# A change to a kernel

A Trainium2 kernel in Tile for eight cores. Each change is traced through the code before it is run; then its result is given, and at the end why.

## The inputs

From the reference program:

~~~python
D_MODEL = 1024
BATCH = 1
SEQ = 512
DEPTH = 2
CHUNK = 64
D_FF = 2816
SSD_WIDTH = D_MODEL // 2
SSD_HEAD_DIM = 64
SSD_HEADS = SSD_WIDTH // SSD_HEAD_DIM
SSD_GROUPS = 2
SSD_STATE = 64
SSD_CONV = 4
SSD_CONV_DIM = SSD_WIDTH + 2 * SSD_GROUPS * SSD_STATE
HG_WIDTH = D_MODEL - SSD_WIDTH
HG_HEADS = 8
HG_VAL_HEAD = HG_WIDTH // HG_HEADS
HG_KEY_HEAD = 64
HG_KEY_DIM = HG_HEADS * HG_KEY_HEAD
HG_CHUNK = 16
D_MIX = SSD_WIDTH + HG_WIDTH
D_PROJ = SSD_WIDTH + SSD_CONV_DIM + SSD_HEADS + 2 * HG_KEY_DIM + 2 * HG_WIDTH
NORM_EPS = 1e-6
kernel_name = "hymba_ssd_hgrn2_macaron_trunk"
_drawn_inputs = setup_float32
def setup_float32(seed: int = 0) -> dict:
    key = jax.random.key(0)
    ks = jax.random.split(key, 24)
    f32 = jnp.float32
    def nrm(k, shape, fan_in):
        return jax.random.normal(k, shape, f32) * (fan_in ** -0.5)
    def gain(k, shape):
        return 1.0 + 0.05 * jax.random.normal(k, shape, f32)
    u = jax.random.uniform(ks[11], (DEPTH, SSD_HEADS), f32)
    dt0 = jnp.exp(u * (jnp.log(0.1) - jnp.log(0.001)) + jnp.log(0.001))
    dt_bias = dt0 + jnp.log(-jnp.expm1(-dt0))
    return {
        "x": jax.random.normal(ks[0], (BATCH, SEQ, D_MODEL), f32),
        "ffn1_norm": gain(ks[1], (DEPTH, D_MODEL)),
        "ffn1_w_gate": nrm(ks[2], (DEPTH, D_MODEL, D_FF), D_MODEL),
        "ffn1_w_up": nrm(ks[3], (DEPTH, D_MODEL, D_FF), D_MODEL),
        "ffn1_w_down": nrm(ks[4], (DEPTH, D_FF, D_MODEL), D_FF),
        "mix_norm": gain(ks[5], (DEPTH, D_MODEL)),
        "w_in": nrm(ks[6], (DEPTH, D_MODEL, D_PROJ), D_MODEL),
        "ssd_conv_w": nrm(ks[7], (DEPTH, SSD_CONV, SSD_CONV_DIM), SSD_CONV),
        "ssd_conv_b": 0.02 * jax.random.normal(ks[8], (DEPTH, SSD_CONV_DIM), f32),
        "ssd_dt_bias": dt_bias,
        "ssd_a_log": jnp.log(jax.random.uniform(ks[9], (DEPTH, SSD_HEADS), f32, 1.0, 16.0)),
        "ssd_d": gain(ks[10], (DEPTH, SSD_HEADS)),
        "ssd_norm_w": gain(ks[12], (DEPTH, SSD_WIDTH)),
        "hg_lb_logits": 0.5 * jax.random.normal(ks[13], (DEPTH, HG_KEY_DIM), f32),
        "hg_norm_w": gain(ks[14], (DEPTH, HG_VAL_HEAD)),
        "w_out": nrm(ks[15], (DEPTH, D_MIX, D_MODEL), D_MIX),
        "ffn2_norm": gain(ks[16], (DEPTH, D_MODEL)),
        "ffn2_w_gate": nrm(ks[17], (DEPTH, D_MODEL, D_FF), D_MODEL),
        "ffn2_w_up": nrm(ks[18], (DEPTH, D_MODEL, D_FF), D_MODEL),
        "ffn2_w_down": nrm(ks[19], (DEPTH, D_FF, D_MODEL), D_FF),
        "final_norm": gain(ks[20], (D_MODEL,)),
    }
def setup_float32(seed=0):
    import zlib
    import numpy as np
    out = dict(_drawn_inputs(seed))
    spreads = {}
    factors = {'ssd_conv_b': 2.851}
    for name, (base, spread) in spreads.items():
        noise = np.random.default_rng([zlib.crc32(name.encode()), seed]).standard_normal(out[name].shape)
        drawn = base * np.exp(spread * noise) if base else spread * noise
        out[name] = __import__('jax').numpy.asarray(drawn.astype(out[name].dtype))
    for name, factor in factors.items():
        out[name] = (out[name] * factor).astype(out[name].dtype)
    return out
def setup_inputs():
    return {k: jnp.asarray(v).astype(jnp.bfloat16) for k, v in setup_float32(0).items()}
~~~

## The kernel

This version passes the check below.

~~~python
import numpy as np
import ml_dtypes
import concourse.bass as bass
from concourse import mybir
BF = mybir.dt.bfloat16
F32 = mybir.dt.float32
ACTF = mybir.ActivationFunctionType
ALU = mybir.AluOpType
EPS = 1e-6
SHARD = ("core_a", "core_b", "hbm")
NH = 2
HT = 512 // NH
TS = HT // 8
NB = HT // 128
FT = [(0, 128), (128, 128), (256, 96)]
C_HALF, C_TRI, C_STR, C_NEG, C_M16, C_NORM, C_CHK, C_ROWB = (0, 128, 256, 384, 512, 640, 704, 712)
C_N = 840
R_TA, R_TB, R_LB, R_YN, R_N = 0, 8, 16, 18, 34
def input_shard_spec():
    return {
        "ffn1_w_gate": (None, None, SHARD),
        "ffn1_w_up": (None, None, SHARD),
        "ffn1_w_down": (None, SHARD, None),
        "ffn2_w_gate": (None, None, SHARD),
        "ffn2_w_up": (None, None, SHARD),
        "ffn2_w_down": (None, SHARD, None),
    }
def _consts():
    c = np.zeros((128, C_N), np.float32)
    i = np.arange(128)
    c[:, C_HALF:C_HALF + 128] = 0.5 * np.eye(128)
    c[:, C_TRI:C_TRI + 128] = i[:, None] <= i[None, :]
    c[:, C_STR:C_STR + 128] = i[:, None] > i[None, :]
    c[:, C_NEG:C_NEG + 128] = -29952.0 * (i[:, None] > i[None, :])
    c[:, C_M16:C_M16 + 128] = (i[:, None] <= i[None, :]) & (i[:, None] // 16 == i[None, :] // 16)
    c[:64, C_NORM:C_NORM + 64] = 1.0 / 64
    c[64:, C_NORM:C_NORM + 64] = 1.0 / 256
    c[:, C_CHK:C_CHK + 8] = i[:, None] // 16 == np.arange(8)[None, :]
    c[[R_TB + 3, R_TB + 7], C_ROWB + 64:C_ROWB + 128] = 1.0
    return c.astype(ml_dtypes.bfloat16)
BIAS = {"F": 0.0, "M": 150.0, "T": 400.0, "U": 400.0}
class Op:
    def __init__(self, eng, fn, reads, writes, dur, lag=130):
        keys = lambda aps: {(ap.tensor.name, q) for ap in aps for q in range(ap.start_partition() // 64, (ap.start_partition() + ap.shape[0] + 63) // 64)}
        self.eng, self.fn, self.dur, self.lag = eng, fn, dur, 200 if eng == "P" else lag
        self.reads, self.writes = keys(reads), keys(writes)
class Lazy:
    def __init__(self, eng, name):
        self._eng, self._name = eng, name
    def __getattr__(self, meth):
        real, name = getattr(self._eng, meth), self._name
        def make(*a, **k):
            aps = [x for x in list(a) + list(k.values()) if isinstance(x, bass.AP)]
            n = 1
            for d in aps[0].shape[1:]:
                n *= d
            wide = n
            for x in aps[1:]:
                if "scan" in meth:
                    wide = 2 * n
            if name == "P":
                dur = max(16, 0.51 * n) * (4 if aps[-1].dtype == F32 else 1)
            elif name == "A":
                dur = 60 + 0.85 * n
            elif name == "G":
                dur = 60 + (0.87 if meth in ("memset", "tensor_copy") else 2.2) * n
            else:
                dur = 67 + (0.52 if meth == "tensor_scalar" else 1.04) * wide
            return Op(name, lambda: real(*a, **k), aps[1:] + ([aps[0]] if meth == "copy_predicated" else []), aps[:1], dur)
        return make
def kernel(tc, ins, outs):
    nc = tc.nc
    out = outs[0]
    V, A, P, SP, G = nc.vector, nc.scalar, nc.tensor, nc.sync, nc.gpsimd
    act = A.activation
    mm = P.matmul
    pid = nc.partition_id()
    grp = pid // 4
    groups = [list(range(8))]
    with tc.sbuf_pool(name="w", bufs=1) as wp, tc.sbuf_pool(name="k", bufs=2) as kp, \
            tc.psum_pool(name="ps", bufs=1) as pp:
        cst = wp.tile([128, C_N], BF, name="cst")
        rows = wp.tile([56, 128], BF, name="rows")
        rowb = wp.tile([R_N, 128], BF, name="rowb")
        xrow = wp.tile([64, 1024], BF, name="xrow")
        scb = wp.tile([128, 3, 2], BF, name="scb")
        identt = wp.tile([128, 128], BF, name="identt")
        ones1kt = wp.tile([128, 128], BF, name="ones1kt")
        onest = wp.tile([128, 64], BF, name="onest")
        onesf = wp.tile([128, 128], F32, name="onesf")
        epsc = wp.tile([128, 1], F32, name="epsc")
        ident, ones1k = identt[:], ones1kt[:]
        A.preload_act_table_set("natural_log_exp_and_others")
        cdram = nc.inline_tensor(_consts(), name="cst_tab")
        for h in range(NH):
            SP.dma_start(out=xrow[h * TS:(h + 1) * TS, :], in_=ins["x"][0, bass.ds(pid * TS + h * HT, TS), :])
        for n, nm in enumerate(("ffn1_norm", "mix_norm", "ffn2_norm")):
            A.dma_start(out=rows[n * 16:n * 16 + 16, :], in_=ins[nm][:, :].rearrange("l (k p) -> (l k) p", p=128))
        A.dma_start(out=rows[48:56, :], in_=ins["final_norm"][:].rearrange("(k p) -> k p", p=128))
        G.memset(identt[:], 0.0)
        G.affine_select(out=identt[:], in_=identt[:], compare_op=ALU.not_equal, fill=1.0, base=0,
                        pattern=[[-1, 128]], channel_multiplier=1)
        V.memset(ones1kt[:], 1.0 / 1024)
        V.memset(epsc[:], EPS)
        V.memset(onesf[:], 1.0)
        V.memset(onest[:], 1.0)
        brow = wp.tile([1, 2, 2, 128], BF, name="brow")
        oner = wp.tile([1, HT], BF, name="oner")
        V.memset(brow[:], 0.0)
        V.memset(oner[:], 1.0)
        Wgu, Wd, Wm, Wo = {}, {}, {}, {}
        todo = []
        pace = wp.tile([1, 4], BF, name="pace")
        def load(dst, src):
            todo.append((dst, src))
        def flush(n, gate=None):
            for _ in range(min(n, len(todo))):
                dst, src = todo.pop(0)
                if gate is not None:
                    SP.dma_start(out=pace[:], in_=gate)
                SP.dma_start(out=dst, in_=src)
        def load_ffn(l, n):
            g = wp.tile([128, 8, 704], BF, name=f"wgu{l}{n}")
            d = wp.tile([128, 3, 1024], BF, name=f"wd{l}{n}")
            wg = [ins[f"ffn{n}_w_{nm}"][l].rearrange("(k p) f -> p k f", p=128) for nm in ("gate", "up")]
            for j in range(2):
                for k in range(0, 8, 4):
                    load(g[:, k:k + 4, j * 352:j * 352 + 352], wg[j][:, k:k + 4, :])
            wd = ins[f"ffn{n}_w_down"]
            for k in range(2):
                load(d[:, k, :], wd[l, k * 128:k * 128 + 128, :])
            load(d[0:96, 2, :], wd[l, 256:352, :])
            Wgu[l, n], Wd[l, n] = g, d
        def load_mix(l):
            m = wp.tile([128, 8, 513], BF, name=f"wm{l}")
            w = ins["w_in"][l].rearrange("(k p) f -> p k f", p=128)
            cols = [(0, grp * 64 + 1024), (64, pid * 64 + 512), (128, grp * 64 + 1152), (192, pid * 64),
                    (256, pid * 64 + 2312), (320, pid * 64 + 1800), (384, pid * 64 + 2824), (448, pid * 64 + 1288)]
            for dst, src in cols:
                load(m[:, :, dst:dst + 64], w[:, :, bass.ds(src, 64)])
            load(m[:, :, 512:513], w[:, :, bass.ds(pid + 1280, 1)])
            Wm[l] = m
        def load_out(l):
            o = wp.tile([128, 8, 1024], BF, name=f"wo{l}", tag="wo")
            wo = ins["w_out"]
            for i, p0 in enumerate((64, 0)):
                w = wo[l, i * 512:i * 512 + 512, :].rearrange("(c p) n -> p c n", p=64)
                for c in range(0, 8, 4):
                    load(o[p0:p0 + 64, c:c + 4, :], w[:, c:c + 4, :])
            Wo[l] = o
        load_ffn(0, 1)
        flush(4)
        SP.dma_start(out=cst[:], in_=cdram[:, :])
        SP.dma_start(out=rowb[:], in_=cdram[0:R_N, C_ROWB:C_ROWB + 128])
        cw, cb = ins["ssd_conv_w"], ins["ssd_conv_b"]
        cwr = lambda s: cw[:, :, s].rearrange("l k c -> (l k) c")
        sB, sX, sC = bass.ds(grp * 64 + 512, 64), bass.ds(pid * 64, 64), bass.ds(grp * 64 + 640, 64)
        SP.dma_start(out=rowb[R_TA:R_TA + 8, 0:64], in_=cwr(sB))
        SP.dma_start(out=rowb[R_TA:R_TA + 8, 64:128], in_=cwr(sX))
        SP.dma_start(out=rowb[R_TB:R_TB + 8, 0:64], in_=cwr(sC))
        SP.dma_start(out=rowb[R_LB:R_LB + 2, 64:128], in_=ins["hg_lb_logits"][:, bass.ds(pid * 64, 64)])
        SP.dma_start(out=rowb[R_YN:R_YN + 16, 64:128], in_=ins["ssd_norm_w"][:, :].rearrange("l (c p) -> (l c) p", p=64))
        for l in range(2):
            SP.dma_start(out=rowb[R_YN + 8 * l:R_YN + 8 * l + 8, 0:64], in_=ins["hg_norm_w"][l:l + 1, :].to_broadcast([8, 64]))
        SP.dma_start(out=brow[0:1, :, 0, 0:64], in_=cb[:, sB].unsqueeze(0))
        SP.dma_start(out=brow[0:1, :, 0, 64:128], in_=cb[:, sX].unsqueeze(0))
        SP.dma_start(out=brow[0:1, :, 1, 0:64], in_=cb[:, sC].unsqueeze(0))
        for n, nm in enumerate(("ssd_a_log", "ssd_dt_bias", "ssd_d")):
            for l in range(2):
                SP.dma_start(out=scb[:, n, l:l + 1], in_=ins[nm][l:l + 1, bass.ds(pid, 1)].to_broadcast([128, 1]))
        load_mix(0)
        load_out(0)
        load_ffn(0, 2)
        load_ffn(1, 1)
        load_mix(1)
        half = cst[:, C_HALF:C_HALF + 128]
        tri = cst[:, C_TRI:C_TRI + 128]
        strict = cst[:, C_STR:C_STR + 128]
        negm = cst[:, C_NEG:C_NEG + 128]
        m16 = cst[:, C_M16:C_M16 + 128].bitcast(mybir.dt.uint16)
        chk = cst[:, C_CHK:C_CHK + 8]
        PB = {"F": 2, "M": 2, "B": 1}
        def psA(name, dt=F32, tag="M"):
            return pp.tile([128, 2, 256], dt, name=name, tag=tag, bufs=PB[tag])
        def psS(shape, name, dt=F32):
            return pp.tile(shape, dt, name=name, tag="S", bufs=2)
        def psR(shape, name, dt=F32):
            return pp.tile(shape, dt, name=name, tag="R", bufs=1)
        hrecv = [wp.tile([128, 8, 8, TS], BF, name=f"hrecv{h}") for h in range(NH)]
        precv = [wp.tile([128, 8, 8, TS], BF, name=f"precv{h}") for h in range(NH)]
        yrecv = [wp.tile([128, 8, TS], BF, name=f"yrecv{h}") for h in range(NH)]
        frecv = [wp.tile([128, 8, 256], BF, name=f"frecv{h}") for h in range(NH)]
        xT = [wp.tile([128, 8, TS], F32, name=f"xT{h}") for h in range(NH)]
        raw = [wp.tile([128, 2, 3 + 512], BF, name=f"raw{l}") for l in range(2)]
        SM = [wp.tile([128, NB, 128], BF, name=f"sm{i}") for i in range(NH)]
        for t in raw:
            G.memset(t[:, :, 0:3], 0.0)
        for t in SM:
            G.memset(t[:], 0.0)
        import contextlib
        stk = contextlib.ExitStack()
        stk.enter_context(tc.manual_schedule())
        shared = [t[:] for t in hrecv + precv + yrecv + frecv]
        with tc.collective(replica_groups=groups, shared_outs=shared, sems=2 + 4 * 3 * NH) as cc:
            nsem = [0]
            def exch_now(dst, src, **kw):
                s = cc.sems[nsem[0]]
                nsem[0] += 1
                inc = cc.remote_dma_broadcast_einops(dst, src, remote_sem=s, **kw)
                cc.wait_inc(s, inc, acquire=[dst])
            xps = psA("xps", BF)
            xp = xps[:].rearrange("p a b -> p (a b)").rearrange("p (k t) -> p k t", k=8)
            for k in range(8):
                P.transpose(xp[:, k, :], xrow[:, k * 128:(k + 1) * 128], ident[0:64, 0:64])
            for h in range(NH):
                V.tensor_copy(xT[h][:], xp[:, :, h * TS:(h + 1) * TS])
            tabp = psS([128, 56], "tabp", BF)
            tab = wp.tile([128, 56], F32, name="tab")
            P.transpose(tabp[:], rows[:], ident[0:56, 0:56])
            V.tensor_copy(tab[:], tabp[:])
            V, A, P, G = (Lazy(e, n) for e, n in ((nc.vector, "V"), (nc.scalar, "A"), (nc.tensor, "P"), (nc.gpsimd, "G")))
            act, mm = A.activation, P.matmul
            def exch(dst, src, **kw):
                return Op("G", lambda: exch_now(dst, src, **kw), [src], [dst], 100, 1300 if "rearrange" in kw and dst.shape[1] * dst.shape[2] <= 256 else 3400)
            def run(gen):
                for op in gen:
                    op.fn()
            def rsqrt_ms(dst, src, n0, n1):
                yield act(dst, src, ACTF.Ln, bias=epsc[n0:n1, 0:1])
                yield act(dst, dst, ACTF.Exp, scale=-0.5)
            def norm(h, widx, last=False):
                sq = kp.tile([128, 8, TS], BF, name="sq")
                yield act(sq[:], xT[h][:], ACTF.Square)
                xw = kp.tile([128, 8, TS], F32, name="xw")
                yield G.tensor_tensor(xw[:], xT[h][:], tab[:, widx * 8:widx * 8 + 8].unsqueeze(2).to_broadcast([128, 8, TS]), ALU.mult)
                st = psR([128, TS], "st")
                for k in range(8):
                    yield mm(st[:], lhsT=ones1k, rhs=sq[:, k, :], start=(k == 0), stop=(k == 7))
                rs = kp.tile([128, TS], F32, name="rs")
                yield from rsqrt_ms(rs[:], st[:], 0, 128)
                hs = kp.tile([128, 8, TS], BF, name="hs")
                yield V.tensor_tensor(hs[:], xw[:], rs[:].unsqueeze(1).to_broadcast([128, 8, TS]), ALU.mult)
                if not last:
                    yield exch(hrecv[h][:], hs[:], repeat="R p k t -> S p R k t")
                    return
                fo = kp.tile([128, 256], BF, name="fo")
                fp = psR([128, 1, 256], "fp", BF)
                for q in range(4):
                    for j in range(2):
                        yield P.transpose(fp[32 * q:32 * q + 32, 0, j * 128:j * 128 + 128], hs[:, 2 * q + j, :], ident,
                                    tile_position=(0, 32 * q))
                yield V.tensor_copy(fo[:], fp[:, 0, :])
                yield exch(frecv[h][:], fo[:], repeat="R p f -> S p R f")
                for q in range(4):
                    SP.dma_start(out=out[0, h * HT:(h + 1) * HT, q * 256:q * 256 + 256].rearrange("(r p) f -> p r f", p=TS),
                                 in_=frecv[h][32 * q:32 * q + 32])
            run(norm(0, 0))
            flush(3)
            run(norm(1, 0))
            flush(2)
            tb = wp.tile([128, R_N], F32, name="tb")
            diag = wp.tile([128, 2, 2, 4, 128], BF, name="diag")
            scf = wp.tile([128, 3, 2], F32, name="scf")
            acol = wp.tile([128, 2], F32, name="acol")
            diagD = wp.tile([128, 2, 64], BF, name="diagD")
            lbw = wp.tile([128, 8], F32, name="lbw")
            w = lambda i, n=1: lbw[64:128, i:i + n]
            lbc, lnoml = w(4), w(6)
            def setup_pe():
                V, A, P = nc.vector, nc.scalar, nc.tensor
                tbp = psS([128, R_N], "tbp", BF)
                P.transpose(tbp[:], rowb[:], ident[0:R_N, 0:R_N])
                V.tensor_copy(tb[:], tbp[:])
                for l in range(2):
                    for j in range(2):
                        for k in range(4):
                            c = (R_TA, R_TB)[j] + 4 * l + k
                            V.tensor_scalar(diag[:, l, j, k, :], ident, tb[:, c:c + 1], None, ALU.mult)
            def setup_act():
                V, act = nc.vector, nc.scalar.activation
                V.tensor_copy(scf[:], scb[:])
                act(acol[:], scf[:, 0, :], ACTF.Exp)
                V.tensor_scalar(acol[:], acol[:], -1.0, None, ALU.mult)
                V.memset(diagD[:], 0.0)
                for l in range(2):
                    V.tensor_scalar(diagD[64:128, l, :], ident[64:128, 64:128], scf[64:128, 2, l:l + 1], None, ALU.mult)
                L0, L1 = tb[64:128, R_LB:R_LB + 1], tb[64:128, R_LB + 1:R_LB + 2]
                V.tensor_tensor(w(0), L0, L1, ALU.max)
                V.tensor_tensor(w(1), L0, w(0), ALU.subtract)
                V.tensor_tensor(w(2), L1, w(0), ALU.subtract)
                act(w(1, 2), w(1, 2), ACTF.Exp)
                V.tensor_tensor(w(3), w(1), w(2), ALU.add)
                V.reciprocal(w(3), w(3))
                V.tensor_tensor(w(4), w(2), w(3), ALU.mult)
                V.tensor_tensor(w(5), w(1), w(3), ALU.mult)
                act(w(6), w(5), ACTF.Ln)
            def ffn(l, n, h):
                g, d = Wgu[l, n], Wd[l, n]
                hr = hrecv[h]
                a = kp.tile([128, 3, HT], BF, name="a")
                npace = 2 if (l, n, h) == (0, 1, 0) else 1
                def glu(fi, ps):
                    M = FT[fi][1]
                    e = kp.tile([128, HT], F32, name="e")
                    yield act(e[0:M], ps[0:M, 0, :], ACTF.Exp, scale=-1.0)
                    up = kp.tile([128, HT], BF, name="up")
                    yield act(up[0:M], ps[0:M, 1, :], ACTF.Copy)
                    gs = kp.tile([128, HT], F32, name="gs")
                    yield V.tensor_scalar(e[0:M], e[0:M], 1e18, None, ALU.min)
                    yield V.tensor_tensor(gs[0:M], up[0:M], ps[0:M, 0, :], ALU.mult)
                    yield act(e[0:M], e[0:M], ACTF.Ln, bias=1.0)
                    yield act(e[0:M], e[0:M], ACTF.Exp, scale=-1.0)
                    yield V.tensor_tensor(a[0:M, fi, :], gs[0:M], e[0:M], ALU.mult)
                    flush(npace, a[0:1, fi, 0:4])
                prev = None
                for fi, (f0, M) in enumerate(FT):
                    ps = psA("gu", tag="F")
                    for j in range(2):
                        for k in range(8):
                            yield mm(ps[0:M, j, :], lhsT=g[:, k, j * 352 + f0:j * 352 + f0 + M], rhs=hr[:, :, k, :],
                               start=(k == 0), stop=(k == 7))
                        if j == 0 and fi > 0:
                            yield from glu(fi - 1, prev)
                        if j == 1 and fi == 2:
                            yield from glu(fi, ps)
                    prev = ps
                snd = kp.tile([128, 8, 8, TS], BF, name="snd")
                dn = {}
                def down(q, fis):
                    if q not in dn:
                        dn[q] = psA("dn", tag="F")
                    for j in range(2):
                        dc = 2 * q + j
                        for fi in fis:
                            M = FT[fi][1]
                            yield mm(dn[q][:, j, :], lhsT=d[0:M, fi, dc * 128:dc * 128 + 128], rhs=a[0:M, fi, :],
                               start=(fi == 0 and j == 0), stop=(fi == 2 and j == 1))
                def evac(q):
                    for j in range(2):
                        dst = snd[:, :, 2 * q + j, :]
                        src = dn[q][:, j, :].rearrange("p (s t) -> p s t", s=8)
                        if j == 0:
                            yield V.tensor_copy(dst, src)
                        else:
                            yield act(dst, src, ACTF.Copy)
                    flush(npace, snd[0:1, 0, 2 * q + 1, 0:4])
                yield from down(0, (0, 1))
                yield from down(1, (0, 1))
                yield from down(0, (2,))
                yield from evac(0)
                yield from down(1, (2,))
                yield from evac(1)
                yield from down(2, (0, 1, 2))
                yield from evac(2)
                yield from down(3, (0, 1, 2))
                yield from evac(3)
                yield exch(precv[h][:], snd[:], rearrange="R p S k t -> S p R k t")
            def ffn_tail(h, widx, last=False):
                ps = psR([128, 8, TS], "red")
                for r in range(8):
                    yield mm(ps[:], lhsT=half, rhs=precv[h][:, r, :, :], start=(r == 0), stop=(r == 7))
                yield V.tensor_tensor(xT[h][:], xT[h][:], ps[:], ALU.add)
                yield from norm(h, widx, last)
            SS32 = [wp.tile([64, 64], F32, name=f"ss32_{l}") for l in range(2)]
            HS32 = [wp.tile([128, 64], F32, name=f"hs32_{l}") for l in range(2)]
            def mix(l, h):
                m, hr = Wm[l], hrecv[h]
                W = lambda nm, dt=F32, fr=HT: kp.tile([128, fr], dt, name=nm, bufs=1)
                if (l, h) == (0, 0):
                    setup_act()
                def proj(ps, j, c0):
                    for k in range(8):
                        yield mm(ps[:, j, :], lhsT=m[:, k, c0 + j * 128:c0 + j * 128 + 128], rhs=hr[:, :, k, :],
                           start=(k == 0), stop=(k == 7))
                psb = psA("pb", tag="B")
                eb = kp.tile([128, 2, HT], F32, name="eb", bufs=1)
                ef, egq = eb[64:128, 0, :], eb[:, 1, :]
                f = psb[64:128, 0, :]
                KV = W("KV", BF)
                yield from proj(psb, 0, 256)
                yield act(ef, f, ACTF.Exp, scale=-1.0)
                yield V.tensor_scalar(ef, ef, 1e18, None, ALU.min)
                yield from proj(psb, 1, 256)
                l1T = W("l1T"); l1 = l1T[64:128]
                yield act(l1, ef, ACTF.Ln, bias=1.0)
                if l == 1:
                    l2T = W("l2T"); l2 = l2T[64:128]
                    yield act(l2, ef, ACTF.Ln, bias=1.0, scale=lbc)
                yield act(egq, psb[:, 1, :], ACTF.Exp, scale=-1.0)
                tT = W("tT"); t = tT[64:128]
                yield V.tensor_tensor(t, l1, f, ALU.add)
                psa = psA("pa")
                rw = raw[l]
                r0 = 3 + HT * h
                yield from proj(psa, 0, 0)
                yield V.tensor_scalar(egq, egq, 1e18, None, ALU.min)
                yield act(KV[0:64, :], psb[0:64, 0, :], ACTF.Copy)
                BT = W("BT"); B = BT[64:128]
                for b in range(NB):
                    s_ = slice(b * 128, b * 128 + 128)
                    if l == 0:
                        yield V.tensor_tensor_scan(B[:, s_], onesf[64:128, :], l1[:, s_], 0.0, ALU.mult, ALU.subtract)
                    else:
                        yield V.tensor_tensor_scan(B[:, s_], l2[:, s_], l1[:, s_], 0.0, ALU.add, ALU.subtract)
                yield act(egq, egq, ACTF.Ln, bias=1.0)
                yield act(rw[:, 0, r0:r0 + HT], psa[:, 0, :], ACTF.Copy)
                yield from proj(psa, 1, 0)
                yield act(rw[:, 1, r0:r0 + HT], psa[:, 1, :], ACTF.Copy)
                yield act(egq, egq, ACTF.Exp, scale=-1.0)
                Bc = B.rearrange("p (c i) -> p c i", i=16)
                B4 = B.rearrange("p (b c i) -> p b c i", c=8, i=16)
                bmT = W("bmT"); bm = bmT[64:128]
                yield V.tensor_tensor(bm.rearrange("p (c i) -> p c i", i=16), Bc,
                                Bc[:, :, 7:8].to_broadcast([64, HT // 16, 16]), ALU.subtract)
                RT = kp.tile([128, NB, 8], F32, name="RT"); R = RT[64:128]
                yield V.tensor_tensor(R[:, :, 0:7], B4[:, :, 1:8, 7], B4[:, :, 0:7, 7], ALU.subtract)
                yield V.tensor_tensor(R[:, :, 7], B4[:, :, 7, 15], B4[:, :, 7, 7], ALU.subtract)
                yield V.tensor_tensor(t, t, bm, ALU.add)
                psr = psS([1, HT], "psr")
                for k in range(8):
                    yield mm(psr[:], lhsT=m[:, k, 512:513], rhs=hr[:, :, k, :], start=(k == 0), stop=(k == 7))
                dtr = kp.tile([1, HT], F32, name="dtr")
                keT = W("keT", BF); ke = keT[64:128]
                yield act(ke, t, ACTF.Exp, scale=-1.0, **({"bias": lnoml} if l == 1 else {}))
                yield act(R, R, ACTF.Exp)
                yield act(dtr[:], psr[:], ACTF.Copy)
                yield V.tensor_tensor(KV[64:128, :].rearrange("p (c i) -> p c i", i=16),
                                ke.rearrange("p (c i) -> p c i", i=16),
                                R.rearrange("p b c -> p (b c)").unsqueeze(2).to_broadcast([64, HT // 16, 16]), ALU.mult)
                RR = kp.tile([128, NB, 64, 8], F32, name="RR", bufs=1)
                yield G.tensor_copy(RR[64:128], R.unsqueeze(2).to_broadcast([64, NB, 64, 8]))
                yield G.memset(RR[64:128, :, :, 0:1], 0.0)
                psc = psA("pc")
                for j in range(2):
                    yield mm(psc[:, j, :], lhsT=brow[0:1, l, j, :], rhs=oner[:], start=True, stop=False)
                    for k in range(4):
                        yield mm(psc[:, j, :], lhsT=diag[:, l, j, k, :], rhs=rw[:, j, r0 - 3 + k:r0 - 3 + k + HT],
                           start=False, stop=(k == 3))
                ec = kp.tile([128, 2, HT], F32, name="ec", bufs=1)
                e1T = W("e1T"); e1 = e1T[64:128]
                yield act(e1, bm, ACTF.Exp)
                yield act(ec[:], psc[:], ACTF.Exp, scale=-1.0)
                sgq = W("sgq", BF)
                yield V.tensor_tensor(sgq[:], egq, psb[:, 1, :], ALU.mult)
                q = sgq[64:128]
                qeT = W("qeT", BF); qe = qeT[64:128]
                yield V.tensor_tensor(qe, e1, q, ALU.mult)
                psd = psS([128, NB], "psd")
                for b in range(NB):
                    yield mm(psd[:, b:b + 1], lhsT=dtr[0:1, b * 128:b * 128 + 128], rhs=onesf[0:1, 0:1], start=True, stop=True)
                dts = kp.tile([128, 8, NB], F32, name="dts")
                D = lambda i: dts[:, i, :]
                yield V.tensor_scalar(D(0), psd[:], scf[:, 1, l:l + 1], None, ALU.add)
                tpk = psS([128, NB, 128], "tpk", BF)
                for b in range(NB):
                    yield P.transpose(tpk[:, b, :], KV[:, b * 128:b * 128 + 128], ident)
                vk = kp.tile([128, NB, 128], BF, name="vk", bufs=1)
                yield act(vk[:], tpk[:], ACTF.Copy)
                yield V.scalar_tensor_tensor(D(1), D(0), -1.0, D(0), ALU.mult, ALU.min)
                yield act(D(2), D(1), ACTF.Exp)
                yield act(D(2), D(2), ACTF.Ln, bias=1.0)
                yield V.tensor_scalar(ec[:], ec[:], 1e18, None, ALU.min)
                Ve = kp.tile([128, NB, 64, 8], BF, name="Ve", bufs=1)
                for b in range(NB):
                    yield (V if b == 0 else G).tensor_tensor(Ve[:, b], vk[:, b, 0:64].unsqueeze(2).to_broadcast([128, 64, 8]),
                                                       chk.unsqueeze(1).to_broadcast([128, 64, 8]), ALU.mult)
                yield act(ec[:], ec[:], ACTF.Ln, bias=1.0)
                scp = psS([128, NB, 128], "scp")
                for b in range(NB):
                    s_ = slice(b * 128, b * 128 + 128)
                    yield mm(scp[:, b, :], lhsT=ke[:, s_], rhs=qe[:, s_], start=True, stop=True)
                sm = SM[h]
                yield V.copy_predicated(sm[:], m16.unsqueeze(1).to_broadcast([128, NB, 128]), scp[:])
                yield V.scalar_tensor_tensor(D(3), D(0), 0.0, D(2), ALU.max, ALU.add)
                yield V.tensor_scalar(D(4), D(3), acol[:, l:l + 1], None, ALU.mult)
                hib = kp.tile([128, NB], BF, name="hib")
                yield V.tensor_copy(hib[:], D(4))
                yield V.tensor_tensor(D(5), D(4), hib[:], ALU.subtract)
                yield act(ec[:], ec[:], ACTF.Exp, scale=-1.0)
                U = [psA("U0", tag="B"), psA("U1")]
                U = [u[:].rearrange("p a b -> p (a b)") for u in U]
                ST = kp.tile([128, NB, 64, 8], BF, name="ST", bufs=1)
                def scan(b):
                    yield mm(U[b][64:128, :], lhsT=vk[:, b, 64:128], rhs=Ve[:, b], start=True, stop=True)
                    yield V.tensor_tensor_scan(ST[64:128, b].rearrange("p v c -> p (v c)"), RR[64:128, b].rearrange("p v c -> p (v c)"),
                                         U[b][64:128, :], 0.0, ALU.mult, ALU.add)
                yield from scan(0)
                Tt = kp.tile([128, 2, NB, 128], BF, name="Tt", bufs=1)
                for b in range(NB):
                    yield act(Tt[:, 0, b, :], tri, ACTF.Copy, scale=D(4)[:, b:b + 1])
                    yield act(Tt[:, 1, b, :], tri, ACTF.Copy, scale=D(5)[:, b:b + 1])
                sab = kp.tile([128, 2, HT], BF, name="sab")
                yield V.tensor_tensor(sab[:], ec[:], psc[:], ALU.mult)
                eBT = W("eBT"); eB = eBT[64:128]
                yield act(eB, B, ACTF.Exp)
                sd = psA("sd")
                T2 = lambda i: Tt[:, i].rearrange("p b t -> p (b t)")
                yield mm(sd[:, 0, :], lhsT=strict, rhs=T2(0), start=True, stop=False)
                yield mm(sd[:, 0, :], lhsT=strict, rhs=T2(1), start=False, stop=False)
                yield mm(sd[:, 0, :], lhsT=ident, rhs=negm.unsqueeze(1).to_broadcast([128, NB, 128]), start=False, stop=True)
                yield mm(sd[0:64, 1, :], lhsT=onest[:], rhs=T2(0), start=True, stop=False)
                yield mm(sd[0:64, 1, :], lhsT=onest[:], rhs=T2(1), start=False, stop=True)
                Lm = kp.tile([128, NB, 128], F32, name="Lm", bufs=1)
                yield act(Lm[:].rearrange("p b t -> p (b t)"), sd[:, 0, :], ACTF.Exp)
                Ea = kp.tile([64, NB, 128], F32, name="Ea", bufs=1)
                yield act(Ea[:].rearrange("p b t -> p (b t)"), sd[0:64, 1, :], ACTF.Exp)
                qBT = W("qBT", BF); qB = qBT[64:128]
                yield G.tensor_tensor(qB, eB, q, ALU.mult)
                yield from scan(1)
                cbp = psS([128, NB, 128], "cbp")
                for b in range(NB):
                    s_ = slice(b * 128, b * 128 + 128)
                    yield mm(cbp[:, b, :], lhsT=sab[0:64, 0, s_], rhs=sab[0:64, 1, s_], start=True, stop=True)
                Gm = kp.tile([128, NB, 128], BF, name="Gm", bufs=1)
                yield V.tensor_tensor(Gm[:], Lm[:], cbp[:], ALU.mult)
                tps = psS([128, NB, 128], "tps", BF)
                for b in range(NB):
                    yield P.transpose(tps[:, b, :], sab[:, 0, b * 128:b * 128 + 128], ident)
                Bx = kp.tile([128, NB, 128], BF, name="Bx", bufs=1)
                yield V.tensor_tensor(Bx[:, :, 0:64], tps[:, :, 0:64], Lm[:, :, 127:128].to_broadcast([128, NB, 64]), ALU.mult)
                yield V.tensor_tensor(Bx[:, :, 64:128], tps[:, :, 64:128], D(3).unsqueeze(2).to_broadcast([128, NB, 64]), ALU.mult)
                CE = kp.tile([64, NB, 128], BF, name="CE", bufs=1)
                yield G.tensor_tensor(CE[:].rearrange("p b t -> p (b t)"), Ea[:].rearrange("p b t -> p (b t)"), sab[0:64, 1, :], ALU.mult)
                O = psA("O", tag="B")[:, 0, :]
                Hn = HS32[l][64:128]
                def inner_h(b):
                    first = (h == 0 and b == 0)
                    s_ = slice(b * 128, b * 128 + 128)
                    Oh = O[0:64, s_]
                    yield mm(Oh, lhsT=vk[:, b, 0:64], rhs=sm[:, b, :], start=True, stop=False)
                    if not first:
                        yield mm(Oh, lhsT=Hb[l][64:128, :], rhs=qB[:, s_], start=False, stop=False)
                    for c in range(1, 8):
                        c_ = slice(b * 128 + c * 16, b * 128 + c * 16 + 16)
                        yield mm(O[0:64, c_], lhsT=ST[64:128, b, :, c - 1], rhs=qe[:, c_], start=False, stop=(c == 7))
                    if first:
                        yield V.tensor_copy(Hn, ST[64:128, b, :, 7])
                    else:
                        yield V.scalar_tensor_tensor(Hn, Hn, eB[:, b * 128 + 127:b * 128 + 128], ST[64:128, b, :, 7], ALU.mult, ALU.add)
                    Hb[l] = kp.tile([128, 64], BF, name="Hb")
                    yield act(Hb[l][64:128], Hn, ACTF.Copy)
                def inner_s(b, cp):
                    first = (h == 0 and b == 0)
                    s_ = slice(b * 128, b * 128 + 128)
                    Oy = O[64:128, s_]
                    yield mm(Oy, lhsT=Bx[:, b, 64:128], rhs=Gm[:, b, :], start=True, stop=False)
                    yield mm(Oy, lhsT=diagD[:, l, :], rhs=sab[:, 0, s_], start=False, stop=first)
                    if not first:
                        yield mm(Oy, lhsT=Sb[l][:], rhs=CE[:, b, :], start=False, stop=True)
                    if first:
                        yield V.tensor_copy(SS32[l][:], cp[:, b, :])
                    else:
                        yield V.scalar_tensor_tensor(SS32[l][:], SS32[l][:], Ea[:, b, 127:128], cp[:, b, :], ALU.mult, ALU.add)
                    Sb[l] = kp.tile([64, 64], BF, name="Sb")
                    yield act(Sb[l][:], SS32[l][:], ACTF.Copy)
                yield from inner_h(0)
                cp = psS([64, NB, 64], "cp")
                for b in range(NB):
                    yield mm(cp[:, b, :], lhsT=Bx[:, b, 0:64], rhs=Bx[:, b, 64:128], start=True, stop=True)
                yield from inner_s(0, cp)
                yield from inner_h(1)
                yield from inner_s(1, cp)
                osq = kp.tile([64, HT], BF, name="osq", bufs=1)
                yield act(osq[:], O[0:64, :], ACTF.Square)
                ys = kp.tile([128, HT], BF, name="ys")
                yield V.tensor_tensor(ys[64:128, :], O[64:128, :], sab[64:128, 1, :], ALU.mult)
                og = kp.tile([64, HT], F32, name="og", bufs=1)
                yield V.tensor_tensor(og[:], O[0:64, :], sgq[0:64, :], ALU.mult)
                hst = psS([64, HT], "hst")
                yield mm(hst[:], lhsT=cst[0:64, C_NORM:C_NORM + 64], rhs=osq[:], start=True, stop=True)
                hrs = kp.tile([64, HT], F32, name="hrs", bufs=1)
                yield from rsqrt_ms(hrs[:], hst[:], 0, 64)
                yield V.tensor_tensor(ys[0:64, :], og[:], hrs[:], ALU.mult)
                yield exch(yrecv[h][:], ys[:].rearrange("p (s t) -> p s t", s=8), rearrange="R p S t -> S p R t")
            Sb, Hb = {}, {}
            def mix_tail(l, h, widx):
                yr = yrecv[h]
                ysq = kp.tile([128, 8, TS], BF, name="ysq")
                yield act(ysq[64:128], yr[64:128], ACTF.Square)
                yst = psR([128, 2, TS], "yst")
                for j in range(4):
                    yield mm(yst[64:128], lhsT=cst[64:128, C_NORM:C_NORM + 64],
                       rhs=ysq[64:128].rearrange("p (g j) t -> p g j t", g=2)[:, :, j, :], start=(j == 0), stop=(j == 3))
                yw = kp.tile([128, 8, TS], BF, name="yw")
                c = R_YN + 8 * l
                yield V.tensor_tensor(yw[:], yr[:], tb[:, c:c + 8].unsqueeze(2).to_broadcast([128, 8, TS]), ALU.mult)
                yrs = kp.tile([128, 2, TS], F32, name="yrs")
                yield from rsqrt_ms(yrs[64:128], yst[64:128], 64, 128)
                for g in range(2):
                    yield V.tensor_tensor(yw[64:128, 4 * g:4 * g + 4, :], yw[64:128, 4 * g:4 * g + 4, :],
                                    yrs[64:128, g, :].unsqueeze(1).to_broadcast([64, 4, TS]), ALU.mult)
                ps = psR([128, 8, TS], "red")
                for dc in range(8):
                    for c in range(8):
                        yield mm(ps[:, dc, :], lhsT=Wo[l][:, c, dc * 128:dc * 128 + 128], rhs=yw[:, c, :], start=(c == 0), stop=(c == 7))
                yield V.tensor_tensor(xT[h][:], xT[h][:], ps[:], ALU.add)
                if l == 0 and h == NH - 1:
                    load_out(1)
                    load_ffn(1, 2)
                yield from norm(h, widx)
            def stream(h):
                for l in range(2):
                    yield from ffn(l, 1, h)
                    yield from ffn_tail(h, 2 + l)
                    yield from mix(l, h)
                    yield from mix_tail(l, h, 4 + l)
                    yield from ffn(l, 2, h)
                    yield from ffn_tail(h, (1 if l == 0 else 6), last=(l == 1))
            def stage(h):
                for l in range(2):
                    for nm, gen in (("F", ffn(l, 1, h)), ("T", ffn_tail(h, 2 + l)), ("M", mix(l, h)),
                                    ("U", mix_tail(l, h, 4 + l)), ("F", ffn(l, 2, h)),
                                    ("T", ffn_tail(h, (1 if l == 0 else 6), last=(l == 1)))):
                        yield nm, gen
            eng = {"P": 0.0, "V": 0.0, "A": 0.0, "G": 0.0}
            wrote, used, last = {}, {}, {}
            def start(op):
                t = eng[op.eng]
                for key in op.reads:
                    if not (op.eng == "P" and last.get(key) == "P"):
                        t = max(t, wrote.get(key, 0.0))
                for key in op.writes:
                    if not (op.eng == "P" and last.get(key) == "P"):
                        t = max(t, wrote.get(key, 0.0))
                    t = max(t, used.get(key, 0.0))
                return t
            def issue(op):
                t = start(op)
                eng[op.eng] = t + op.dur
                done = t + op.dur + op.lag
                for key in op.reads:
                    used[key] = max(used.get(key, 0.0), t + op.dur + 60)
                for key in op.writes:
                    wrote[key], last[key] = done, op.eng
                op.fn()
            stages = [stage(h) for h in range(NH)]
            cur, head, holder = [None] * NH, [None] * NH, {}
            lock = {"F": "F", "M": "M", "T": "T", "U": "T"}
            def advance(h):
                while True:
                    if cur[h] is None:
                        cur[h] = next(stages[h], None)
                        if cur[h] is None:
                            head[h] = None
                            return
                        head[h] = "lock"
                    nm, gen = cur[h]
                    if head[h] == "lock":
                        if holder.get(lock[nm], h) != h:
                            return
                        holder[lock[nm]] = h
                    head[h] = next(gen, None)
                    if head[h] is not None:
                        return
                    del holder[lock[nm]]
                    cur[h] = None
            begun = 0
            for h in range(NH):
                advance(h)
            while any(x is not None for x in head):
                for h in range(NH):
                    if head[h] == "lock":
                        advance(h)
                est = [(start(x) - BIAS[cur[h][0]], cur[h][0] == "F", h) for h, x in enumerate(head) if isinstance(x, Op)]
                h = min(est)[2]
                issue(head[h])
                advance(h)
                begun += 1
                if begun == 16:
                    setup_pe()
        stk.close()
~~~

## The check

Each version is built for the chip and then run in the instruction-level simulator with its race detector on. The run must end, and the outputs must be finite and agree with the reference within bounds. A version can fail by a data race, a semaphore race, a deadlock, NaN or inf, wrong values, a read of memory that it has not written, or a refusal by the build. The simulator fills memory that was never written with NaN and refuses most reads of bytes that still belong to an earlier tile. Tile gives a tile its slot at its first write; tiles of one tag take their slots in the order in which the code first writes them, while other ready work may be reordered; a deadlock over slots is found when the kernel is built.

## Change 1, to the kernel above

~~~diff
--- before.py
+++ after.py
@@ -150,7 +150,7 @@
             Wo[l] = o
         load_ffn(0, 1)
         flush(4)
-        SP.dma_start(out=cst[:], in_=cdram[:, :])
+        load(cst[:], cdram[:, :])
         SP.dma_start(out=rowb[:], in_=cdram[0:R_N, C_ROWB:C_ROWB + 128])
         cw, cb = ins["ssd_conv_w"], ins["ssd_conv_b"]
         cwr = lambda s: cw[:, :, s].rearrange("l k c -> (l k) c")
@@ -255,6 +255,7 @@
                     SP.dma_start(out=out[0, h * HT:(h + 1) * HT, q * 256:q * 256 + 256].rearrange("(r p) f -> p r f", p=TS),
                                  in_=frecv[h][32 * q:32 * q + 32])
             run(norm(0, 0))
+            flush(1, hrecv[0][0:1, 0, 0, 0:4])
             flush(3)
             run(norm(1, 0))
             flush(2)
@@ -419,7 +420,7 @@
                 psr = psS([1, HT], "psr")
                 for k in range(8):
                     yield mm(psr[:], lhsT=m[:, k, 512:513], rhs=hr[:, :, k, :], start=(k == 0), stop=(k == 7))
-                dtr = kp.tile([1, HT], F32, name="dtr")
+                dtr = kp.tile([1, HT], F32, name="dtr", bufs=1)
                 keT = W("keT", BF); ke = keT[64:128]
                 yield act(ke, t, ACTF.Exp, scale=-1.0, **({"bias": lnoml} if l == 1 else {}))
                 yield act(R, R, ACTF.Exp)
@@ -598,14 +599,6 @@
                     load_out(1)
                     load_ffn(1, 2)
                 yield from norm(h, widx)
-            def stream(h):
-                for l in range(2):
-                    yield from ffn(l, 1, h)
-                    yield from ffn_tail(h, 2 + l)
-                    yield from mix(l, h)
-                    yield from mix_tail(l, h, 4 + l)
-                    yield from ffn(l, 2, h)
-                    yield from ffn_tail(h, (1 if l == 0 else 6), last=(l == 1))
             def stage(h):
                 for l in range(2):
                     for nm, gen in (("F", ffn(l, 1, h)), ("T", ffn_tail(h, 2 + l)), ("M", mix(l, h)),
~~~

### Trace

1. The hunks, in order.
   - Hunk 1: `SP.dma_start(out=cst[:], in_=cdram[:, :])` becomes `load(cst[:], cdram[:, :])`. The table is appended to `todo` instead of being issued at once.
   - Hunk 2: `flush(1, hrecv[0][0:1, 0, 0, 0:4])` goes between `run(norm(0, 0))` and `flush(3)`. It touches `pace`, `hrecv[0]` and one weight load.
   - Hunk 3: tile `dtr`, [1, 256] F32, goes from the pool's two slots to `bufs=1`.
   - Hunk 4: the generator `stream` is removed.

2. Hunk 1: is `cst` still written before every read? `load_ffn(0, 1)` appends four gate/up entries and three down entries. `flush(4)` pops the four, so `todo` is wd0, wd1, wd2 when `cst` is appended, followed by the nine entries of `load_mix(0)` and the rest. After `run(norm(0, 0))`, `flush(1, ...)` pops wd0 and `flush(3)` pops wd1, wd2, `cst`.
   `half`, `tri`, `strict`, `negm`, `m16` and `chk` are only slices when they are made. The first instruction that reads them is `mm(ps[:], lhsT=half, ...)` in `ffn_tail`, emitted much later. `norm` uses `ident` and `ones1k`, which on-chip instructions make. `rowb` comes from `cdram` directly, and `setup_pe` reads `rowb` and `ident`. The write therefore precedes all reads in program order, and Tile places the semaphore.

3. Does the rest of the load order shift, so that a weight is read before its load is emitted? The passing code popped 4+3+2 = 9 entries before the streams, leaving 34 of 43. The new code pops 4+1+3+2 = 10 of 44, again leaving 34. The last two popped are the first two `load_mix(0)` entries in both. From `ffn(0, 1, 0)` on, each `flush(npace, ...)` pops the same entry as before, so every weight load precedes the same reads.

4. Hunk 2, legality. `hrecv[0]` is [128, 8, 8, 32] BF, and the index `[0:1, 0, 0, 0:4]` gives [1, 4]. `pace` is [1, 4] BF. It is a plain copy from the SP queue with no cast, SBUF to SBUF, inside both tensors. `FT`, `kp` and the PSUM tags are untouched.

5. Is the gate read ordered after the first data? `run(norm(0, 0))` has already executed `exch_now`, whose `cc.wait_inc(s, inc, acquire=[dst])` names `hrecv[0]`. The later DMA read depends on that acquire, as the P reads of `hr` do. `frecv` is read by SP in the same manner at the end.

6. Can the wait deadlock? SP now stalls until all eight cores have sent `hs` for half 0. Each core's send needs `xrow`, `rows`, `tab` and on-chip constants. The SP and scalar DMAs that bring those precede the gate in each queue. Wd0 and later loads are needed only by `down`, after `hrecv[0]` arrives. No wait closes a circle.

7. Is the new read finished before a peer overwrites `hrecv[0]`? The second write comes from each peer's `norm(0, 2)`, inside its `ffn_tail`. That follows the peer's wait for this core's `precv[0]` send. This core's send follows `snd`, which follows the `down` matmuls, which read `d`.
   The existing readers of `hrecv[0]`, the gate and up matmuls, lie on that chain. The pace copy is a separate reader. Its completion is awaited on SP by the next pace copy (both write `pace`), in `glu(0)`. Nothing before the `precv[0]` exchange waits on what follows that. The local broadcast into `hrecv[0]` would wait for this core's own copy, but that does not hold back the peers. The explicit waits alone therefore do not cover the read.

8. Does the queue cover it? The pace copy is issued on SP immediately before wd0, `d[:, 0, :]`, of shape [128, 1024]. The Trainium skill, on DMA bandwidth and descriptors, says that within one queue of one SDMA engine a later descriptor's completion guarantees that earlier ones have finished reading, though not writing. It also says that HWDGE uses the lowest-numbered k engines. A slowest dimension of 4 gives the pace copy at most four engines, while the 128-partition load uses all sixteen, so wd0 runs on every engine that the pace copy used. The `down` matmuls with `fi == 0` wait for wd0's full count.
   Thus the read is finished before wd0 is complete, hence before `snd`, the `precv[0]` send and the peers' rewrite. The page's warning concerns an earlier write that is not yet landed; the write here is to `pace`, whose next write is awaited. Whether the race detector credits this read ordering is not printed, and it is the one open point.

9. Does the unordered completion of the pace copy harm anything else? The contents of `pace` are never read. Wd0 overwrites fresh tile `wd01`, with no earlier reader. `flush(3)` writes other regions and `cst`, which has no earlier accessor. Nothing conflicts.

10. Hunk 3: `dtr` is written by `act(dtr[:], psr[:], ACTF.Copy)` and read by the two `psd` matmuls of the same `mix`. Its single slot is asked for again by the next `mix`. The lock `"M"` lets only one `mix` be in emission, `holder` being released only when the generator ends. So all readers of the old `dtr` are emitted before the next write. ScalarE then waits for two earlier matmuls, which read `dtr` and `onesf`. There is no cycle, and 1 KiB per partition is freed.
    `W` tiles such as `l1T` have `bufs=1` under the same lock.

11. Hunk 4: `stages = [stage(h) for h in range(NH)]` is what drives the work, and `stream` has no call in the printed code. No instruction or wait goes with it. `Op` timing sees no DMA from `flush`, so the instruction order chosen by `min(est)` is unchanged too.

12. Weighing. Load order, constants, the `dtr` slot and the dead code all close. The riskiest access is the SP read of `hrecv[0]`, a buffer that peers rewrite. No semaphore wait of its own covers it; the line that closes it is the wd0 `SP.dma_start(out=dst, in_=src)` behind it in the same queue, which the `down` matmuls await. If a detector demands an explicit wait, the failure would be a data race there. The forecast is a pass, with that reservation.

Verdict before the run: it passes the check (chance of passing: 66 in 100).

### Result

The version failed with a data race.

~~~text
concourse.bass_interp.WorkerRaceCondition: Worker process crashed during simulation: 2 (exit code 1), 3 (exit code 1), 4 (exit code 1), 5 (exit code 1), 6 (exit code 1), 7 (exit code 1), 8 (exit code 1)
Worker 2 raised bass_rust.RaceCondition: Multi-core race on hrecv0_170: prior op issued by core 1, current op issued by core 0 (detected on core 1)
WRITE(hrecv0_170) without proper synchronization with prior op READ(hrecv0_170) that updates DMAHW3_88 to 64, but this WRITE only waited on DMAHW3_88 >= 48. The prior op is SDMA packets on HWDGE queue of SP (qSPDynamicHW) engines 0,1,2,3 (#23 on engine 0).
Prior Instruction I-228 :  SP DMACopy wait:S[DMAHW3_88]>=48 out=[dt.bfloat16@pace_139_set:[[4, 1], [1, 4], [1, 1]]] in=[dt.bfloat16@hrecv0_170_set:[[2048, 1], [1, 4], [1, 1]]] queue=qSPDynamicHW mode=Copy oob_is_err=True cce_op=AluOpType.bypass single_packet=False ant_dge_precooked=False  update:S[DMAHW3_88]+=16 layer=timed_kernel
Current Instruction I-497 :  PL RemoteDMABroadcastHostgenTriggerAnt wait:S[DVE_88]>=45 out=[dt.bfloat16@hrecv0_170_set:[[2048, 128], [1, 2048]]] in=[dt.bfloat16@hs_494_set:[[256, 128], [1, 256]]] contiguous_bytes=512 remote_sem=104 remote_sem_name=collective_3_88 local_sem_update=SyncUpdate(sync_type='semaphore', id=127, ant_name='DMAHOSTGEN0_88', update_mode='sem-add-imm', update_value=16, update_reg=None) src_stride_d=0 src_stride_i=262144 src_stride_j=0 dst_stride_s=512 dst_stride_i=262144 dst_stride_j=0 dim_i=128 dim_j=1 dst_shared=False cce=0 cce_dtype=0 replica_group_size=8 port_peer_onl [cut]
Prior Instruction Traceback:
File "kernel.py", line 258, in kernel
flush(1, hrecv[0][0:1, 0, 0, 0:4])
File "kernel.py", line 120, in flush
SP.dma_start(out=pace[:], in_=gate)
Current Instruction Traceback:
File "kernel.py
~~~

## Trying a fix

Step 7 found it: I-228, the pace copy on core 1, takes DMAHW3_88 to 64, while core 0's I-497 is ordered only after 48. A repair must put that completion before a wd load; a second copy into `pace` does so without stalling a compute engine.

~~~diff
--- before.py
+++ after.py
@@ -257,5 +257,6 @@
             run(norm(0, 0))
             flush(1, hrecv[0][0:1, 0, 0, 0:4])
-            flush(3)
+            flush(1, ident[0:1, 0:4])
+            flush(2)
             run(norm(1, 0))
             flush(2)
~~~

The second pace copy overwrites `pace`, so SP must wait for I-228's completion before it issues wd1. The `fi == 1` down matmuls await wd1 and precede `snd` and the `precv[0]` send, which every peer awaits before rewriting `hrecv[0]`. Four entries are still popped, and `identt` is local and never rewritten. The risk is that the wait between the two pace copies is left out; the many later pace copies rely on the same wait, so a pass is likely. Chance of passing: 85 in 100.

The patched version passed the check.

The run confirms that a second pace copy ahead of wd1 gives the peers' rewrite an order that the detector accepts; the patched version was not run on a chip. This removes the reported race by a real wait and keeps the gate on `hrecv[0]`. It gives up the overlap of the first copy with the issue of wd1, wd2 and `cst`. A repair need not put that completion before a wd load, though. Gating on a local tile such as `hs`, from inside `norm`, would remove the read of `hrecv[0]` itself.

## Why change 1 failed

The rule is the detector's: a peer's write must come after the full completion count of the read, through waits that lead to what the peer awaits. Before the change SP did not read `hrecv[0]`, and its matmul readers lay on that chain. On a chip likely only the checker objects: in one queue of one DMA engine, wd0's later write comes after the copy's earlier read.

The trace in hindsight. The false step is 12. Step 8's account of the queue agrees with the Trainium skill's page on DMA bandwidth and descriptors, and its doubt about the detector was right. Step 12 then let the queue decide, calling wd0 "the line that closes it", and forecast a pass. Step 7 had already found that "The explicit waits alone therefore do not cover the read". The check runs with a race detector, and the same page tells authors to order DMAs by completion semaphore, so step 7's finding should have ranked first.

In the failing version the next copy into `pace`, in `glu(0)`, does await the first copy. However, the way to the `precv[0]` send waits neither for that later copy nor for the loads behind it. The patched version moves such a wait ahead of wd1, which the `down` matmuls do await.

Step 6's "SP now stalls until all eight cores have sent" is true, though `cc.wait_inc` itself holds no engine: the pace copy waits because it reads a buffer named in `acquire=[dst]`. One smaller slip is in the same step: "Wd0 and later loads are needed only by `down`" is too narrow, since `cst` is first read in `ffn_tail` and the `load_mix(0)` entries feed `mix`. Both come after `hrecv[0]` arrives, so the step's conclusion stands.

Step 5's likeness to the final read of `frecv` is right for the order after the first data, which is all that it claims. Each `frecv` buffer is sent once and not rewritten, so it settles nothing about a rewrite. The counts in step 3 agree: 9 then 10 popped, 34 left.

To carry over. When a change adds a DMA read of a buffer that peers rewrite, check that the DMA's own completion count is awaited before the signal that lets a peer send again; same-queue read order was not credited here.
